# A change to a kernel

A Trainium2 kernel in Tile for eight cores. Each change is traced through the code before it is run; then its result is given, and at the end why.

## The inputs

From the reference program:

~~~python
D_MODEL = 1024
BATCH = 1
SEQ = 1024
DEPTH = 1
CTX_LEN = 256
GRID_W = 64
HEAD_DIM = 64
GQA_HEADS = 8
GQA_KV_HEADS = 2
GQA_GROUP = GQA_HEADS // GQA_KV_HEADS
DIFF_HEADS = 4
DIFF_V_DIM = 2 * HEAD_DIM
MIX_WIDTH = GQA_HEADS * HEAD_DIM + DIFF_HEADS * DIFF_V_DIM
A_Q_COLS = GQA_HEADS * HEAD_DIM
A_KV_COLS = GQA_KV_HEADS * HEAD_DIM
B_QK_COLS = DIFF_HEADS * 2 * HEAD_DIM
B_V_COLS = DIFF_HEADS * DIFF_V_DIM
QKV_COLS = A_Q_COLS + 2 * A_KV_COLS + 2 * B_QK_COLS + B_V_COLS
Q_BLOCK = 128
ROPE_THETA = 10000.0
N_EXPERTS = 32
TOP_K = 4
D_FF = D_MODEL
SWIGLU_ALPHA = 1.702
SWIGLU_LIMIT = 7.0
EXPERT_BLOCK = 128
N_MOD = 6
EPS = 1e-6
kernel_name = 'hybrid_gqa_diffattn_moe_dit_layer'
_drawn_inputs = setup_float32
def setup_float32(seed: int = 0) -> dict:
    key = jax.random.key(0)
    ks = jax.random.split(key, 21)
    f32 = jnp.float32
    nrm = lambda k, shape, s: jax.random.normal(k, shape, f32) * s
    return {
        'x': nrm(ks[0], (BATCH, SEQ, D_MODEL), 1.0),
        'c': nrm(ks[1], (BATCH, D_MODEL), 1.0),
        'ctx': nrm(ks[2], (BATCH, CTX_LEN, D_MODEL), 1.0),
        'c_ctx': nrm(ks[3], (D_MODEL,), 1.0),
        'w_ada': nrm(ks[4], (DEPTH, D_MODEL, N_MOD * D_MODEL), 0.5 * D_MODEL ** -0.5),
        'b_ada': nrm(ks[5], (DEPTH, N_MOD * D_MODEL), 0.02),
        'g_attn': 1.0 + nrm(ks[6], (DEPTH, D_MODEL), 0.05),
        'w_qkv': nrm(ks[7], (DEPTH, D_MODEL, QKV_COLS), D_MODEL ** -0.5),
        'gqa_q_norm': 1.0 + nrm(ks[8], (DEPTH, HEAD_DIM), 0.05),
        'gqa_k_norm': 1.0 + nrm(ks[9], (DEPTH, HEAD_DIM), 0.05),
        'diff_lambda': nrm(ks[10], (DEPTH, 4, HEAD_DIM), 0.1),
        'diff_subln': 1.0 + nrm(ks[11], (DEPTH, DIFF_V_DIM), 0.05),
        'w_o': nrm(ks[12], (DEPTH, MIX_WIDTH, D_MODEL), MIX_WIDTH ** -0.5),
        'g_ffn': 1.0 + nrm(ks[13], (DEPTH, D_MODEL), 0.05),
        'w_router': nrm(ks[14], (DEPTH, D_MODEL, N_EXPERTS), D_MODEL ** -0.5),
        'b_router': nrm(ks[15], (DEPTH, N_EXPERTS), 0.01),
        'w_in': nrm(ks[16], (DEPTH, N_EXPERTS, D_MODEL, 2 * D_FF), D_MODEL ** -0.5),
        'b_in': nrm(ks[17], (DEPTH, N_EXPERTS, 2 * D_FF), 0.02),
        'w_out': nrm(ks[18], (DEPTH, N_EXPERTS, D_FF, D_MODEL), D_FF ** -0.5),
        'b_out': nrm(ks[19], (DEPTH, N_EXPERTS, D_MODEL), 0.02),
        'g_final': 1.0 + nrm(ks[20], (D_MODEL,), 0.05),
    }
def setup_float32(seed=0):
    import zlib
    import numpy as np
    out = dict(_drawn_inputs(seed))
    spreads = {}
    factors = {'g_attn': 5.981,
     'gqa_q_norm': 8.0,
     'gqa_k_norm': 8.0,
     'diff_lambda': 3.655,
     'diff_subln': 3.831,
     'b_router': 21.079,
     'b_in': 23.407,
     'b_out': 29.661,
     'g_ffn': 3.292}
    for name, (base, spread) in spreads.items():
        noise = np.random.default_rng([zlib.crc32(name.encode()), seed]).standard_normal(out[name].shape)
        drawn = base * np.exp(spread * noise) if base else spread * noise
        out[name] = __import__('jax').numpy.asarray(drawn.astype(out[name].dtype))
    for name, factor in factors.items():
        out[name] = (out[name] * factor).astype(out[name].dtype)
    return out
def setup_inputs():
    return {k: jnp.asarray(v).astype(jnp.bfloat16) for k, v in setup_float32(0).items()}
~~~

## The kernel

This version passes the check below. Parts that the changes do not touch are left out, as marked.

~~~python
import math
import numpy as np
import concourse.bass as bass
from concourse import mybir
from concourse.engine_type import EngineType
F32 = mybir.dt.float32
BF = mybir.dt.bfloat16
FR = mybir.dt.float32r
F16 = mybir.dt.float16
U32 = mybir.dt.uint32
ALU = mybir.AluOpType
AF = mybir.ActivationFunctionType
AX = mybir.AxisListType
GROUPS = [list(range(8))]
EPS = 1e-6
CAP = 192
BLKS = [(0, 128), (128, 64)]
def input_shard_spec():
    ex = ("core_a", "core_b", "hbm")
    return {
        "w_in": (None, ex, None, None),
        "b_in": (None, ex, None),
        "w_out": (None, ex, None, None),
        "b_out": (None, ex, None),
    }
def _tables():
    rows = 1024 // 64
    row = np.repeat(np.arange(rows, dtype=np.float32), 64)
    col = np.tile(np.arange(64, dtype=np.float32), rows)
    inv = 10000.0 ** (-np.arange(16, dtype=np.float32) / 16)
    ang = np.stack([row[:, None] * inv, col[:, None] * inv], axis=1).astype(np.float32)
    cos, sin = np.cos(ang), np.sin(ang)
    c = np.stack([cos, cos], axis=2).reshape(1024, 64)
    s = np.stack([-sin, sin], axis=2).reshape(1024, 64)
    f = lambda a: a.reshape(8, 128, 64).transpose(1, 0, 2).reshape(128, 512)
    return np.concatenate([f(c), f(s)], axis=1).astype(np.float32)
def _consts():
    p = np.arange(128, dtype=np.float32)[:, None]
    return np.concatenate(
        [
            np.eye(128, dtype=np.float32),
            np.tile(np.arange(1, CAP + 1, dtype=np.float32)[None, :], (128, 1)),
# ... lines 43 to 45 left out
            np.tile(np.arange(8, dtype=np.float32)[None, :], (128, 1)),
# ... lines 47 to 50 left out
def kernel(tc, ins, outs):
    nc = tc.nc
    V, A, P, T, S = nc.vector, nc.scalar, nc.gpsimd, nc.tensor, nc.sync
# ... lines 54 to 60 left out
    NCST = 128 + CAP + 3 + 8 + 128
    modrow_d = nc.dram_tensor("modrow", [32, 128], F32)
    h2_d = nc.dram_tensor("h2all", [1024, 1024], BF)
    y_d = nc.dram_tensor("ypart", [1280, 1024], BF)
    with tc.sbuf_pool(name="arena", bufs=1) as ar, tc.sbuf_pool(name="sm", bufs=1) as sm, tc.sbuf_pool(
        name="wk", bufs=2
    ) as wk:
        def at(name, shape, dt, off):
            return ar.tile(shape, dt, name=name, tag=name, offset=off)
        x_sb = at("x_sb", [128, 10, 1024], BF, 0)
        xT = at("xT", [128, 8, 1280], FR, 20480)
        wx = at("wx", [128, 8, 448], FR, 61440)
        wcx = at("wcx", [128, 8, 384], FR, 75776)
        wq = at("wq", [128, 8, 448], BF, 88064)
        rows = at("rows", [128, 10, 448], F32, 95232)
        TC = at("TC", [128, 8, 2, 64], F32, 113152)
        TS = at("TS", [128, 8, 2, 64], F32, 117248)
# ... lines 78 to 82 left out
        vec = sm.tile([18, 128], BF, name="vec")
        vec2 = sm.tile([76, 128], BF, name="vec2")
        gq = sm.tile([128, 2, 64], BF, name="gq")
        idf = sm.tile([128, 128], F32, name="idf")
        xo = sm.tile([128, 1024], BF, name="xo")
        tabs = at("tabs", [128, 2, 8, 64], F32, 139776)
        cst = sm.tile([128, NCST - 128], F32, name="cst")
        dl = sm.tile([128, 4, 64], BF, name="dl")
        subg = sm.tile([128, 128], BF, name="subg")
        brt = sm.tile([128, 32], BF, name="brt")
        wrt = sm.tile([128, 8, 32], BF, name="wrt")
        idb = sm.tile([128, 128], BF, name="idb")
        idr = sm.tile([128, 128], FR, name="idr")
        idh = sm.tile([128, 128], F16, name="idh")
        trih = sm.tile([128, 128], F16, name="trih")
        onesh = sm.tile([128, 128], F16, name="onesh")
        half = sm.tile([128, 32], F32, name="half")
        zt = sm.tile([128, 1024], BF, name="zt")
        warm = sm.tile([128, 1], F32, name="warm")
        iota1 = cst[:, 0:CAP]
        pcol = cst[:, CAP : 1 + CAP]
        trash = [cst[:, 1 + CAP : 2 + CAP], cst[:, 2 + CAP : 3 + CAP]]
        jrow = cst[:, 3 + CAP : 11 + CAP]
        vcol = sm.tile([128, 76], F32, name="vcol")
        vc = sm.tile([128, 18], F32, name="vc")
        va = sm.tile([128, 10, 65], F16, name="va")
        vb = sm.tile([128, 10, 129], F16, name="vb")
        lam = sm.tile([128, 1], F32, name="lam")
        ss = sm.tile([128, 10], F32, name="ss")
        rs = sm.tile([128, 10], F32, name="rs")
        mods = sm.tile([128, 8, 5], F32, name="mods")
        m2r = sm.tile([4, 128], F32, name="m2r")
        av = sm.tile([128, 2, 8], F32, name="av")
        shh = sm.tile([128, 2, 8], F16, name="shh")
        bx = sm.tile([128, 448], F32, name="bx")
        bc = sm.tile([128, 384], F32, name="bc")
        s2 = sm.tile([128, 10, 2], F32, name="s2")
        r2 = sm.tile([128, 10, 2], F32, name="r2")
        mxp = sm.tile([128, 2, 8, 2], F32, name="mxp")
        mxb = sm.tile([128, 16 + 128], BF, name="mxb")
        m1x = sm.tile([128, 5], F32, name="m1x")
        def rsqrt(dst, src, n, scale):
            tmp = wk.tile([128, n], F32, name="rsq", tag=f"rsq{n}")
            V.tensor_scalar(tmp[:], src, scale, EPS, op0=ALU.mult, op1=ALU.add)
            P.tensor_tensor(dst, tmp[:], half[:, 0:n], ALU.pow)
# ... lines 128 to 137 left out
        def wchunk(e, kind, h):
            i = len(chunks)
            ct = at(f"wc{i}", [128, 8, 512] if kind < 2 else [128, 4, 1024], BF, 69632 + 8192 * (i % 10))
            if kind < 2:
                src = w_in[e, :, kind * 1024 + h * 512 : kind * 1024 + h * 512 + 512].rearrange("(k p) c -> p k c", p=128)
            else:
                src = w_out[e, h * 512 : h * 512 + 512, :].rearrange("(k p) c -> p k c", p=128)
            S.dma_start(out=ct[:], in_=src)
            chunks.append(ct)
            return ct
        def load_expert(e):
            d = {}
            for h in range(2):
                d[0, h] = wchunk(e, 0, h)
                d[1, h] = wchunk(e, 1, h)
            d[2, 0] = wchunk(e, 2, 0)
            d[2, 1] = wchunk(e, 2, 1)
            return d
        ORDER = {EngineType.PE, EngineType.Activation, EngineType.DVE, EngineType.SP}
        with tc.manual_schedule(engines=ORDER):
# ... lines 158 to 167 left out
            def wq_load(lo, w, src):
                return S.dma_start(out=wq[:, :, lo : lo + w], in_=wqv[:, :, bass.ds(src, w)])
            wq_load(64, 64, kv * 64 + 512)
            wq_load(192, 64, pid * 64 + 1280)
            S.dma_start(out=vec2[0:8, :], in_=ins["g_attn"][0].rearrange("(a b) -> a b", b=128))
            wq_load(256, 64, kv * 64 + 640)
            wq_load(320, 128, dh * 128 + 1792)
            V.memset(warm[:], 0.0)
            V.memset(s2[:], 1.0)
            A.activation(warm[:], warm[:], AF.Exp)
            P.memset(half[:], -0.5)
            P.memset(onesh[:], 1.0)
            for c in range(2):
                V.memset(qT[c][64:128, :].bitcast(F32), 0.0)
                P.memset(kT[c][64:128, :].bitcast(F32), 1.0)
            V.tensor_copy(idb[:], idf[:])
            V.tensor_copy(idr[:], idf[:])
            psa = tc.psum_pool(name="psa", bufs=1, reuse_waits="tile")
            pp = psa.__enter__()
            banks = dict(tp=(0, 1), mm=(2,), qkv=(3, 4), tq=(5, 6), sp=(0, 2), st=(4, 5, 6), po=(7,), a=(7,), b=(0, 1), h=(2, 3), c=(4,))
            turn = {}
            def pt_(name, shape, dt, tag):
                k = turn[tag] = turn.get(tag, -1) + 1
                bk = banks[tag]
                return pp.tile(shape, dt, name=f"{name}_{tag}{k}", tag=f"{name}_{tag}{k}", offset=2048 * bk[k % len(bk)])
            vps = pt_("vps", [128, 18], BF, "tp")
            T.transpose(vps[:], vec[:], idb[0:18, 0:18])
            V.tensor_copy(vc[:], vps[:])
            e1 = sm.tile([128, 16], F32, name="e1")
            A.activation(e1[:], vc[:, 0:16], AF.Exp, scale=-1.0)
            V.tensor_scalar(e1[:], e1[:], 1.0, None, op0=ALU.add)
            V.reciprocal(e1[:], e1[:])
            sf = sm.tile([128, 2, 8], F32, name="sf")
            V.tensor_tensor(sf[:].rearrange("p v k -> p (v k)"), vc[:, 0:16], e1[:], ALU.mult)
            sc4 = sm.tile([128, 8, 4], BF, name="sc4")
# ... lines 203 to 205 left out
            )
            mp = pt_("mp", [128, 2, 4], F32, "mm")
            for i in range(2):
                for k in range(8):
                    T.matmul(mp[:, i, :], wa1[:, k, i * 128 : i * 128 + 128], sc4[:, k, :], start=k == 0, stop=k == 7)
            m1s = sm.tile([128, 2, 4], F32, name="m1s")
            V.tensor_copy(m1s[:], mp[:])
            m1 = m1x[:, 0:4].rearrange("p (a b) -> p a b", a=2)
            V.tensor_tensor(m1, m1s[:, :, 0:2], m1s[:, :, 2:4], ALU.add)
            m1i = V.tensor_tensor(m1, m1, vc[:, 16:18].unsqueeze(2).to_broadcast([128, 2, 2]), ALU.add)
            scr = at("scr", [128, 1024], BF, 95232)
            A.activation(scr[:], xo[:], AF.Square, accum_out=m1x[:, 4:5])
# ... lines 218 to 221 left out
            tc.add_manual_dep(
# ... lines 223 to 235 left out
            S.dma_start(out=tabs[:], in_=tab[:, :].rearrange("p (a t f) -> p a t f", a=2, t=8))
            S.dma_start(out=vec2[8:12, :], in_=b_ada[bass.ds(pid * 512 + 2048, 512)].rearrange("(a b) -> a b", b=128))
            S.dma_start(out=vec2[12:76, :], in_=b_in.rearrange("e (a b) -> (e a) b", b=128))
            S.dma_start(out=wa2[:], in_=w_ada[:, bass.ds(pid * 512 + 2048, 512)].rearrange("(k p) c -> p k c", p=128))
            S.dma_start(out=cst[:], in_=cst_d[:, 128:NCST])
            S.dma_start(out=dl[:], in_=ins["diff_lambda"][0].partition_broadcast(128))
            S.dma_start(out=subg[:], in_=ins["diff_subln"][0].partition_broadcast(128))
            S.dma_start(out=brt[:], in_=ins["b_router"][0].partition_broadcast(128))
            S.dma_start(out=wrt[:], in_=ins["w_router"][0].rearrange("(k p) c -> p k c", p=128))
            P.memset(va[:, :, 64:65], 1.0)
            P.memset(vb[:, :, 128:129], 1.0)
            P.memset(mxb[:], 0.0)
            P.memset(zt[:], 0.0)
            P.tensor_copy(idh[:], idf[:])
            def xpose(t):
                tp = pt_("tp", [128, 8, 128], BF, "tp")
                for k in range(8):
                    T.transpose(tp[:, k, :], x_sb[:, t, k * 128 : k * 128 + 128], idb[:])
                (V.tensor_copy if t % 2 else A.copy)(xT[:, :, t * 128 : t * 128 + 128], tp[:])
            for t in range(2):
                xpose(t)
            for t in range(2):
                A.activation(scr[:], x_sb[:, t, :], AF.Square, accum_out=ss[:, t : t + 1])
            gps = pt_("gps", [128, 8], BF, "tp")
            T.transpose(gps[:], vec2[0:8, :], idb[0:8, 0:8])
            V.tensor_copy(vcol[:, 0:8], gps[:])
            md = sm.tile([128, 16, 2], F32, name="md")
            V.tensor_copy(md[:].rearrange("p (r i) v -> p r (i v)", i=2), mods[:, :, 0:4])
# ... lines 264 to 268 left out
            def bias(v, bt, c0):
                bp = pt_("bp", [128, 448], F32, "mm")
                for k in range(8):
                    T.matmul(
                        bp[:, 0 : 448 - c0],
                        shh[:, v, k : k + 1].to_broadcast([128, 128]),
                        wq[:, k, c0:448],
                        start=k == 0,
                        stop=k == 7,
                    )
                V.tensor_copy(bt[:], bp[:, 0 : 448 - c0]) if v else A.copy(bt[:], bp[:, 0 : 448 - c0])
            bias(1, bc, 64)
            for k in range(8):
                if k % 3 != 2:
                    A.mul(wcx[:, k, :], wq[:, k, 64:448], av[:, 1, k : k + 1])
                else:
                    V.tensor_scalar(wcx[:, k, :], wq[:, k, 64:448], av[:, 1, k : k + 1], None, op0=ALU.mult)
            bias(0, bx, 0)
            for k in range(8):
                if k < 2:
                    P.tensor_scalar(wx[:, k, :], wq[:, k, :], av[:, 0, k : k + 1], None, op0=ALU.mult)
                elif k < 5:
                    V.tensor_scalar(wx[:, k, :], wq[:, k, :], av[:, 0, k : k + 1], None, op0=ALU.mult)
                else:
                    A.mul(wx[:, k, :], wq[:, k, :], av[:, 0, k : k + 1])
            for g in range(2):
                P.tensor_tensor(
                    TC[:, :, g, :], tabs[:, 0], gq[:, g, :].unsqueeze(1).to_broadcast([128, 8, 64]), ALU.mult
                )
                for h in range(2):
                    for a in range(2):
                        lo, sw = a * 32 + h * 16, a * 32 + (1 - h) * 16
                        P.tensor_tensor(
                            TS[:, :, g, lo : lo + 16],
                            tabs[:, 1, :, lo : lo + 16],
                            gq[:, g, sw : sw + 16].unsqueeze(1).to_broadcast([128, 8, 16]),
                            ALU.mult,
                        )
            rv = rows[:].rearrange("p t (c f) -> p t c f", f=64)
            ev = [0]
            def heads_t(t0, t1, chs):
                n = t1 - t0
                for ch in chs:
                    tq = pt_("tq", [128, 512], F32, "tq")
                    for j in range(n):
                        T.matmul(tq[0:64, j * 128 : j * 128 + 128], qk[:, t0 + j, ch, :], idr[:], start=True, stop=True)
                    off = (t0 if ch % 2 else t0 - 2) * 128
                    dst = (kT if ch % 2 else qT)[ch // 2]
                    A.copy(dst[0:64, off : off + n * 128], tq[0:64, 0 : n * 128])
            def rope(t0, half_, tab_c, tab_s):
                c0 = 128 * half_
                t1_ = at(f"ropa{t0}{half_}", [128, 4, 128], F32, 12288 if half_ else (0, 4096)[t0 // 6])
                t2_ = at(f"ropb{t0}{half_}", [128, 4, 128], F32, 14336 if half_ else (2048, 6144)[t0 // 6])
                rr = rows[:, t0 : t0 + 4, c0 : c0 + 128]
                P.tensor_tensor(
# ... lines 324 to 328 left out
                if half_:
# ... lines 330 to 332 left out
                    for h in range(2):
                        for c in range(2):
                            V.tensor_tensor(o5[:, :, c, :, h, :], r5[:, :, c, :, 1 - h, :], s5[:, :, :, h, :], ALU.mult)
                else:
                    r5 = rr.rearrange("p t (b h f) -> p t b h f", h=2, f=16)
                    o5 = t2_[:].rearrange("p t (b h f) -> p t b h f", h=2, f=16)
# ... lines 339 to 347 left out
            jk = sm.tile([128, 64], F32, name="jk")
            def project(t):
                c0 = 64 if t < 2 else 0
                w = wcx if t < 2 else wx
                ps = pt_("ps", [128, 448], F32, "qkv")
                for k in range(8):
                    T.matmul(ps[:, 0 : 448 - c0], xT[:, k, t * 128 : t * 128 + 128], w[:, k, :], start=k == 0, stop=k == 7)
                V.scalar_tensor_tensor(
                    rows[:, t, c0:448],
                    ps[:, 0 : 448 - c0],
                    rs[:, t : t + 1],
                    (bc if t < 2 else bx)[:],
                    op0=ALU.mult,
                    op1=ALU.add,
# ... lines 362 to 364 left out
            def norms(t0, t1):
                rsqrt(
                    r2[:, t0:t1].rearrange("p a b -> p (a b)"),
                    s2[:, t0:t1].rearrange("p a b -> p (a b)"),
                    2 * (t1 - t0),
                    1.0 / 64,
                )
            def rope_b(t0):
                u = t0 - 2
                rope(t0, 1, tabs[:, 0, u : u + 4].unsqueeze(2).to_broadcast([128, 4, 2, 64]), tabs[:, 1, u : u + 4])
            def rope_a(t0):
                u = t0 - 2
                nv = rv[:, t0 : t0 + 4, 0:2, :]
                V.tensor_tensor(nv, nv, r2[:, t0 : t0 + 4].unsqueeze(3).to_broadcast([128, 4, 2, 64]), ALU.mult)
                rope(t0, 0, TC[:, u : u + 4], TS[:, u : u + 4])
            def values(t0, t1):
                P.tensor_copy(va[:, t0:t1, 0:64], rv[:, t0:t1, 4, :])
                A.copy(vb[:, t0:t1, 0:128], rows[:, t0:t1, 320:448])
            project(0)
            project(1)
# ... lines 385 to 400 left out
            project(4)
            vps2f = pt_("vps2f", [128, 68], F32, "mm")
            T.matmul(vps2f[:], vec2[:], idb[0:76, 8:76], start=True, stop=True)
            V.tensor_copy(vcol[:, 8:76], vps2f[:])
            mp2 = pt_("mp2", [128, 4, 2], F32, "mm")
            for i in range(4):
                for k in range(8):
                    T.matmul(mp2[:, i, :], wa2[:, k, i * 128 : i * 128 + 128], sc4[:, k, 0:4:2], start=k == 0, stop=k == 7)
            m2s = sm.tile([128, 4, 2], F32, name="m2s")
            V.tensor_copy(m2s[:], mp2[:])
            m2 = sm.tile([128, 4], F32, name="m2")
# ... lines 412 to 416 left out
            norms(2, 6)
            m2p = pt_("m2p", [4, 128], F32, "mm")
            T.transpose(m2p[:], m2[:], idf[:])
            V.tensor_copy(m2r[:], m2p[:])
# ... lines 421 to 434 left out
            send = [sm.tile([128, 8, w], F16, name=f"send{w}") for w in (64, 128)]
            recv = [sm.tile([128, 8, w], F16, name=f"recv{w}") for w in (64, 128)]
            order = [(1, 0), (1, 1), (0, 0), (0, 1)]
            pts = [at(f"pt{n}", [128, 10, 512], F16, 10240 * (n % 2)) for n in range(4)]
            def row_max(s, j):
                c, h = order[s]
                i = 4 * h + 2 * (j // 3)
                sp = pt_("sp", [128, 1024], F32, "sp")
                if j % 3 < 2:
                    q = i + j % 3
                    for n in range(2):
                        T.matmul(
                            sp[:, n * 512 : n * 512 + 512],
                            qT[c][:, q * 128 : q * 128 + 128],
                            kT[c][:, n * 512 : n * 512 + 512],
                            start=True,
                            stop=True,
                        )
                    V.tensor_reduce(mxp[:, c, q, 0:1], sp[:], axis=AX.X, op=ALU.max)
                else:
                    for n in range(2):
                        T.matmul(
                            sp[:, n * 256 : n * 256 + 256],
                            qT[c][:, (i + n) * 128 : (i + n) * 128 + 128],
                            kT[c][:, 1024:1280],
# ... lines 460 to 462 left out
                    V.tensor_reduce(
                        mxp[:, c, i : i + 2, 1],
                        sp[:, 0:512].rearrange("p (n f) -> p n f", n=2),
                        axis=AX.X,
                        op=ALU.max,
                    )
            def set_max(s):
                c, h = order[s]
                j = c * 8 + 4 * h
                V.tensor_tensor(
                    mxb[:, 64 + j : 68 + j], mxp[:, c, 4 * h : 4 * h + 4, 0], mxp[:, c, 4 * h : 4 * h + 4, 1], ALU.max
                )
                rp = pt_("rp", [128, 512], F32, "st")
                for n in range(4):
                    T.matmul(rp[:, n * 128 : n * 128 + 128], mxb[:, j + n : j + n + 128], idb[:], start=True, stop=True)
                A.mul(qT[c][64:65, h * 512 : h * 512 + 512], rp[64:65, :], -1.0)
            def weigh(s, kt):
                c, h = order[s]
                st = pt_("st", [128, 512], F32, "st")
                T.matmul(
                    st[:], kT[c][:, kt * 128 : kt * 128 + 128], qT[c][:, h * 512 : h * 512 + 512], start=True, stop=True
                )
                A.activation(pts[s][:, kt, :], st[:], AF.Exp, scale=0.125)
            def mix_v(s, i):
                c, h = order[s]
                v, dv = ((va, 64), (vb, 128))[c]
                po = pt_("po", [128, 129], F32, "po")
                for kt in range(10):
                    T.matmul(
                        po[:, 0 : dv + 1], pts[s][:, kt, i * 128 : i * 128 + 128], v[:, kt, :], start=kt == 0, stop=kt == 9
                    )
                rec = wk.tile([128, 1], F32, name="rec", tag="rec")
                V.reciprocal(rec[:], po[:, dv : dv + 1])
                V.tensor_scalar(send[c][:, 4 * h + i, :], po[:, 0:dv], rec[:], None, op0=ALU.mult)
            def exchange(c):
                with tc.collective(replica_groups=GROUPS, shared_outs=[recv[c][:]], sems=1) as cc:
                    inc = cc.remote_dma_broadcast_einops(
                        recv[c][:], send[c][:], remote_sem=cc.sems[0], rearrange="R p S f -> S p R f"
                    )
                    cc.wait_inc(cc.sems[0], inc, acquire=[recv[c][:]])
            mix = at("mix", [128, 1024], F16, 167584)
            mixT = at("mixT", [128, 8, 128], F16, 169632)
            dd = at("dd", [128, 4, 128], F32, 158368)
            sqd = at("sqd", [128, 4, 128], F32, 160416)
            s4 = sm.tile([128, 4], F32, name="s4")
            r4 = sm.tile([128, 4], F32, name="r4")
            A2 = rowb[:, 2, :]
            wrf = sm.tile([128, 8, 32], FR, name="wrf")
            def diff_mix():
                V.scalar_tensor_tensor(dd[:], recv[1][:, 1:8:2, :], lam[:], recv[1][:, 0:8:2, :], op0=ALU.mult, op1=ALU.add)
                for hh in range(4):
                    A.activation(sqd[:, hh, :], dd[:, hh, :], AF.Square, accum_out=s4[:, hh : hh + 1])
                rsqrt(r4[:], s4[:], 4, 1.0 / 128)
                V.tensor_scalar(r4[:], r4[:], 1.0 - (0.8 - 0.6 * math.exp(0.0)), None, op0=ALU.mult)
                for hh in range(4):
                    V.scalar_tensor_tensor(
                        mix[:, 512 + hh * 128 : 640 + hh * 128],
                        dd[:, hh, :],
                        r4[:, hh : hh + 1],
                        subg[:],
                        op0=ALU.mult,
                        op1=ALU.mult,
                    )
            pieces = [(s, j) for s in range(4) for j in range(6)]
            def more_max(n):
                for _ in range(n):
                    if pieces:
                        row_max(*pieces.pop(0))
# ... lines 531 to 533 left out
            values(6, 10)
            more_max(2)
            rope_a(6)
            more_max(2)
            heads_t(6, 10, (1, 0))
            S.dma_start(out=wo[:], in_=ins["w_o"][0].rearrange("(k p) c -> p k c", p=128))
            S.dma_start(
                out=rowb[:].rearrange("p a b -> p (a b)"),
                in_=modrow_d[:, :].flatten().partition_broadcast(128),
            )
            S.dma_start(out=gff[:], in_=ins["g_ffn"][0].partition_broadcast(128))
            S.dma_start(out=gfi[:], in_=ins["g_final"][:].partition_broadcast(128))
            S.dma_start(out=boutb[:], in_=b_out.partition_broadcast(128))
            S.dma_start(
                out=y_d[:, :].rearrange("(a p) d -> p a d", p=128), in_=zt[:].unsqueeze(1).to_broadcast([128, 10, 1024])
            )
            wts = [load_expert(0)]
            more_max(2)
            lp = sm.tile([128, 2, 64], F32, name="lp")
            ls = sm.tile([128, 2], F32, name="ls")
            set_max(0)
            more_max(2)
            lam_init = 0.8 - 0.6 * math.exp(0.0)
            for s in range(4):
                for kt in range(10):
                    weigh(s, kt)
                    if kt in (0, 1, 3, 4, 6, 7):
                        more_max(1)
                    if s < 3 and kt == 6:
                        set_max(s + 1)
                    if s > 0 and kt in (2, 4, 6, 8):
                        mix_v(s - 1, kt // 2 - 1)
                    if s == 0 and kt == 8:
                        V.tensor_tensor(lp[:], dl[:, 0:4:2, :], dl[:, 1:4:2, :], ALU.mult)
                        V.tensor_reduce(ls[:], lp[:], axis=AX.X, op=ALU.add)
                        A.activation(ls[:], ls[:], AF.Exp)
                        V.tensor_tensor(lam[:], ls[:, 1:2], ls[:, 0:1], ALU.subtract)
                        V.tensor_scalar(lam[:], lam[:], -lam_init, None, op0=ALU.add)
                if s == 2:
                    exchange(1)
                    V.scalar_tensor_tensor(A2, A2, 1.0, gff[:], op0=ALU.add, op1=ALU.mult)
                    P.tensor_copy(wrf[:], wrt[:])
            for i in range(4):
                mix_v(3, i)
            exchange(0)
            diff_mix()
            gtok = sm.tile([128, 8, 4], F32, name="gtok")
            h2 = at("h2", [128, 1024], FR, 154272)
            h2b = [at(f"h2b{n}", [128, 512], BF, 162464 + 1024 * n) for n in range(2)]
            h2T = at("h2T", [128, 8, 128], FR, 158368)
            pws = [pt_(f"pw{n}", [128, 512], F32, "b") for n in range(2)]
            def project_out(kk):
                mt = pt_("mt", [128, 4, 128], F16, "a")
                for k in range(4):
                    kx = 4 * kk + k
                    T.transpose(mt[:, k, :], mix[:, kx * 128 : kx * 128 + 128], idh[:])
                V.tensor_copy(mixT[:, 4 * kk : 4 * kk + 4], mt[:])
                for n in range(2):
                    for k in range(4 * kk, 4 * kk + 4):
                        T.matmul(
                            pws[n][:], mixT[:, k, :], wo[:, k, n * 512 : n * 512 + 512], start=k == 4, stop=k == 3
                        )
            project_out(1)
            A.copy(mix[:, 0:512].rearrange("p (r f) -> p r f", r=8), recv[0][:])
            project_out(0)
            s1 = sm.tile([128, 2], F32, name="s1")
            r1 = sm.tile([128, 1], F32, name="r1")
# ... lines 601 to 610 left out
            V.tensor_tensor(xa[:, 512:1024], x1[:, 512:1024], A2[:, 512:1024], ALU.mult)
            lg = pt_("lg", [128, 32], F32, "c")
            for n in range(2):
                sl = slice(n * 512, n * 512 + 512)
                V.scalar_tensor_tensor(h2[:, sl], xa[:, sl], r1[:], rowb[:, 1, sl], op0=ALU.mult, op1=ALU.add)
                A.copy(h2b[n][:], h2[:, sl].bitcast(F32))
            for n in range(2):
                ht = pt_("ht", [128, 4, 128], F32, "h")
                for k in range(4):
                    kx = 4 * n + k
                    T.matmul(ht[:, k, :], h2[:, kx * 128 : kx * 128 + 128], idr[:], start=True, stop=True)
                (V.tensor_copy if n else A.copy)(h2T[:, 4 * n : 4 * n + 4], ht[:])
                for k in range(4 * n, 4 * n + 4):
                    T.matmul(lg[:], h2T[:, k, :], wrf[:, k, :], start=k == 0, stop=k == 7)
            def gather_h(n):
                sl = slice(n * 512, n * 512 + 512)
                with tc.collective(replica_groups=GROUPS, shared_outs=[h2_d[:, sl]], sems=1) as cc:
                    inc = cc.remote_dma_broadcast_einops(
                        h2_d[:, sl], h2b[n][:], remote_sem=cc.sems[0], repeat="R p f -> S (R p) f"
                    )
                    cc.wait_inc(cc.sems[0], inc, acquire=[h2_d[:, sl]])
            gather_h(0)
            lgs = sm.tile([128, 32], F32, name="lgs")
            V.tensor_tensor(lgs[:], lg[:], brt[:], ALU.add)
            m8 = sm.tile([128, 8], F32, name="m8")
            V.max(m8[:], lgs[:])
            ngm = sm.tile([128, 1], F32, name="ngm")
            V.tensor_scalar(ngm[:], m8[:, 0:1], -1.0, None, op0=ALU.mult)
            ex = sm.tile([128, 32], F32, name="ex")
            A.activation(ex[:], lgs[:], AF.Exp, bias=ngm[:])
            gsum = sm.tile([128, 1], F32, name="gsum")
            V.scalar_tensor_tensor(ex[:], lgs[:], m8[:, 3:4], ex[:], op0=ALU.is_ge, op1=ALU.mult, accum_out=gsum[:])
            V.reciprocal(gsum[:], gsum[:])
            V.tensor_scalar(ex[:], ex[:], gsum[:], None, op0=ALU.mult)
            with tc.collective(replica_groups=GROUPS, shared_outs=[gtok[:]], sems=1) as cc:
                inc = cc.remote_dma_broadcast_einops(
                    gtok[:], ex[:], remote_sem=cc.sems[0], rearrange="R p (S e) -> S p R e", sizes=dict(e=4)
                )
                cc.wait_inc(cc.sems[0], inc, acquire=[gtok[:]])
            gather_h(1)
            psa.__exit__(None, None, None)
            ptok = sm.tile([128, 8, 4], F32, name="ptok")
            mskh = sm.tile([128, 8, 4], F16, name="mskh")
            meta = sm.tile([128, 8, 4, 3], F16, name="meta")
            P.tensor_copy(trih[:], cst[:, 11 + CAP : 139 + CAP])
            P.tensor_copy(meta[:, :, :, 0], pcol.unsqueeze(2).to_broadcast([128, 8, 4]))
            P.tensor_copy(meta[:, :, :, 1], jrow.unsqueeze(2).to_broadcast([128, 8, 4]))
            with tc.psum_pool(name="ps4", bufs=1, reuse_waits="tile") as pp:
                V.tensor_scalar(mskh[:], gtok[:], 0.0, None, op0=ALU.is_gt)
                V.tensor_copy(meta[:, :, :, 2], gtok[:])
                cp = pp.tile([128, 8, 4], F32, name="cp")
                T.matmul(cp[:], trih[:], mskh[:], start=True, stop=False)
                for j in range(7):
                    T.matmul(
                        cp[:, j + 1 : 8, :],
                        onesh[:],
                        mskh[:, j : j + 1, :].to_broadcast([128, 7 - j, 4]),
                        start=False,
                        stop=j == 6,
                    )
                V.tensor_tensor(ptok[:], cp[:], mskh[:], ALU.mult)
        wts += [load_expert(e) for e in range(1, 4)]
        with tc.psum_pool(name="ps5", bufs=2, reuse_waits="tile") as pp, tc.psum_pool(
            name="ps5b", bufs=3, reuse_waits="tile"
        ) as pf:
            nslot = [0]
            def ew(name, shape, dt, off):
                nslot[0] += 1
                return at(f"{name}_{nslot[0]}", shape, dt, off)
            def dispatch(e):
                b = e % 2
                base = 154272 if b else 0
                sh = ew("S", [128, 8, CAP], F16, base)
                V.tensor_tensor(
                    sh[:],
                    iota1.unsqueeze(1).to_broadcast([128, 8, CAP]),
                    ptok[:, :, e : e + 1].to_broadcast([128, 8, CAP]),
                    ALU.is_equal,
                )
                r = []
                for bi, (b0, bn) in enumerate(BLKS):
                    mpp = pp.tile([128, 3], F32, name="mpp", tag="mpp")
                    for j in range(8):
                        T.matmul(mpp[0:bn, :], sh[:, j, b0 : b0 + bn], meta[:, j, e, :], start=j == 0, stop=j == 7)
                    ms = wk.tile([128, 3], F32, name="ms", tag=f"ms{bi}")
                    V.tensor_copy(ms[0:bn], mpp[0:bn])
                    idf_ = wk.tile([128, 2], F32, name="idx_f", tag=f"idxf{bi}")
                    V.scalar_tensor_tensor(
                        idf_[0:bn, 0:1], ms[0:bn, 1:2], 128.0, ms[0:bn, 0:1], op0=ALU.mult, op1=ALU.add
                    )
                    ig = wk.tile([128, 1], U32, name="ig", tag=f"ig{bi}")
                    V.tensor_scalar(ig[0:bn], idf_[0:bn, 0:1], -1.0, 0.0, op0=ALU.add, op1=ALU.max)
                    xg = ew("xg", [128, 1024], BF, base + 3072 + 2048 * bi)
                    P.indirect_dma_start(
                        out=xg[0:bn, :],
                        out_offset=None,
                        in_=h2_d[:, :],
                        in_offset=bass.IndirectOffsetOnAxis(ap=ig[0:bn, 0:1], axis=0),
                    )
                    V.scalar_tensor_tensor(
                        idf_[0:bn, 1:2], ms[0:bn, 0:1], 0.0, trash[bi][0:bn], op0=ALU.is_equal, op1=ALU.mult
                    )
                    isx = wk.tile([128, 1], U32, name="isx", tag=f"isx{bi}")
                    V.scalar_tensor_tensor(
                        isx[0:bn], idf_[0:bn, 0:1], -1.0, idf_[0:bn, 1:2], op0=ALU.add, op1=ALU.add
                    )
                    r.append((ms, isx, xg))
                return base, r
            def ffn(e, wt, disp):
                base, r = disp
                xgT = ew("xgT", [128, 8, CAP], BF, base + 7168)
                for kk in range(2):
                    tpx = pp.tile([128, 4, CAP], BF, name="tpx", tag="tpx")
                    for k in range(4):
                        for bi, (b0, bn) in enumerate(BLKS):
                            kx = kk * 4 + k
                            T.transpose(tpx[:, k, b0 : b0 + bn], r[bi][2][0:bn, kx * 128 : kx * 128 + 128], idb[0:bn, 0:bn])
                    (A.copy if kk else V.tensor_copy)(xgT[:, kk * 4 : kk * 4 + 4, :], tpx[:])
                act = ew("act", [128, 8, CAP], BF, base + 10240)
                for f in range(8):
                    h, fo = f // 4, (f % 4) * 128
                    hp = pf.tile([128, 2, CAP], F32, name="hp", tag="hp")
# ... lines 733 to 737 left out
                    xgl = wk.tile([128, CAP], F32, name="xgl")
# ... lines 739 to 741 left out
                    xl = wk.tile([128, CAP], F32, name="xl")
                    V.tensor_scalar(xl[:], hp[:, 1, :], bl1[:, e * 8 + f : e * 8 + f + 1], 8.0, op0=ALU.add, op1=ALU.min)
                    th = wk.tile([128, CAP], F32, name="th")
                    A.activation(th[:], xgl[:], AF.Tanh, scale=0.851)
                    tt = wk.tile([128, CAP], F32, name="tt")
                    V.scalar_tensor_tensor(tt[:], th[:], 1.0, xgl[:], op0=ALU.add, op1=ALU.mult)
                    V.scalar_tensor_tensor(act[:, f, :], xl[:], -6.0, tt[:], op0=ALU.max, op1=ALU.mult)
                for bi, (b0, bn) in enumerate(BLKS):
# ... lines 750 to 752 left out
                    for n in range(2):
                        sl = slice(n * 512, n * 512 + 512)
                        yp = pp.tile([128, 512], F32, name="yp", tag="mpp")
# ... lines 756 to 761 left out
                        )
                        A.mul(yb[0:bn, sl], ys[0:bn, sl], ms[0:bn, 2:3])
                    P.indirect_dma_start(
                        out=y_d[:, :],
                        out_offset=bass.IndirectOffsetOnAxis(ap=isx[0:bn, 0:1], axis=0),
                        in_=yb[0:bn, :],
                        in_offset=None,
                        compute_op=ALU.add,
                    )
            bl1 = sm.tile([128, 32], F32, name="bl1")
            V.tensor_scalar(
                bl1[:].rearrange("p (e f) -> p e f", e=4),
                vcol[:, 12:76].rearrange("p (e g f) -> p e g f", e=4, g=2)[:, :, 1, :],
                1.0,
                None,
                op0=ALU.add,
            )
            disp = dispatch(0)
            for e in range(4):
                nxt = dispatch(e + 1) if e < 3 else None
                ffn(e, wts[e], disp)
                disp = nxt
        sq9 = at("sq9", [128, 1024], F32, 0)
        s9 = sm.tile([128, 2], F32, name="s9")
        with tc.psum_pool(name="ps6", bufs=2, reuse_waits="tile") as pp:
            yrs = [at(f"yr{n}", [128, 8, 512], BF, 20480 + 8192 * n) for n in range(2)]
            with tc.collective(replica_groups=GROUPS, shared_outs=[y[:] for y in yrs], sems=2) as cc:
                incs = [
                    cc.remote_dma_broadcast_einops(
                        yrs[n][:],
                        y_d[0:1024, n * 512 : n * 512 + 512],
                        remote_sem=cc.sems[n],
                        rearrange="R (S p) f -> S p R f",
                        sizes=dict(p=128),
                    )
                    for n in range(2)
# ... lines 798 to 800 left out
            for n in range(2):
                sl = slice(n * 512, n * 512 + 512)
                yf = pp.tile([128, 512], F32, name="yf", tag="yf")
# ... lines 804 to 810 left out
            r9 = sm.tile([128, 1], F32, name="r9")
# ... lines 812 to 828 left out
~~~

## The check

Each version is built for the chip and then run in the instruction-level simulator with its race detector on. The run must end, and the outputs must be finite and agree with the reference within bounds. A version can fail by a data race, a semaphore race, a deadlock, NaN or inf, wrong values, a read of memory that it has not written, or a refusal by the build. The simulator fills memory that was never written with NaN and refuses most reads of bytes that still belong to an earlier tile. Tile gives a tile its slot at its first write; tiles of one tag take their slots in the order in which the code first writes them, while other ready work may be reordered; a deadlock over slots is found when the kernel is built.

## Change 1, to the kernel above

~~~diff
--- before.py
+++ after.py
@@ -177,6 +177,7 @@
             A.activation(warm[:], warm[:], AF.Exp)
             P.memset(half[:], -0.5)
             P.memset(onesh[:], 1.0)
+            P.memset(zt[:], 0.0)
             for c in range(2):
                 V.memset(qT[c][64:128, :].bitcast(F32), 0.0)
                 P.memset(kT[c][64:128, :].bitcast(F32), 1.0)
@@ -184,7 +185,7 @@
             V.tensor_copy(idr[:], idf[:])
             psa = tc.psum_pool(name="psa", bufs=1, reuse_waits="tile")
             pp = psa.__enter__()
-            banks = dict(tp=(0, 1), mm=(2,), qkv=(3, 4), tq=(5, 6), sp=(0, 2), st=(4, 5, 6), po=(7,), a=(7,), b=(0, 1), h=(2, 3), c=(4,))
+            banks = dict(tp=(0, 1), mm=(2, 7), qkv=(3, 4), tq=(5, 6), sp=(0, 2), st=(4, 5, 6), po=(7,), pe=(0, 1, 2, 3), a=(7,), b=(0, 1), h=(2, 3), c=(4,))
             turn = {}
             def pt_(name, shape, dt, tag):
                 k = turn[tag] = turn.get(tag, -1) + 1
@@ -242,16 +243,18 @@
             S.dma_start(out=subg[:], in_=ins["diff_subln"][0].partition_broadcast(128))
             S.dma_start(out=brt[:], in_=ins["b_router"][0].partition_broadcast(128))
             S.dma_start(out=wrt[:], in_=ins["w_router"][0].rearrange("(k p) c -> p k c", p=128))
+            S.dma_start(
+                out=y_d[:, :].rearrange("(a p) d -> p a d", p=128), in_=zt[:].unsqueeze(1).to_broadcast([128, 10, 1024])
+            )
             P.memset(va[:, :, 64:65], 1.0)
             P.memset(vb[:, :, 128:129], 1.0)
             P.memset(mxb[:], 0.0)
-            P.memset(zt[:], 0.0)
             P.tensor_copy(idh[:], idf[:])
             def xpose(t):
                 tp = pt_("tp", [128, 8, 128], BF, "tp")
                 for k in range(8):
                     T.transpose(tp[:, k, :], x_sb[:, t, k * 128 : k * 128 + 128], idb[:])
-                (V.tensor_copy if t % 2 else A.copy)(xT[:, :, t * 128 : t * 128 + 128], tp[:])
+                (V.tensor_copy if t in (1, 4, 8) else A.copy)(xT[:, :, t * 128 : t * 128 + 128], tp[:])
             for t in range(2):
                 xpose(t)
             for t in range(2):
@@ -483,17 +486,27 @@
                     st[:], kT[c][:, kt * 128 : kt * 128 + 128], qT[c][:, h * 512 : h * 512 + 512], start=True, stop=True
                 )
                 A.activation(pts[s][:, kt, :], st[:], AF.Exp, scale=0.125)
+            late = []
+            pos = []
             def mix_v(s, i):
                 c, h = order[s]
                 v, dv = ((va, 64), (vb, 128))[c]
-                po = pt_("po", [128, 129], F32, "po")
+                if s == 3:
+                    po = pt_("po", [128, 129], F32, "pe")
+                else:
+                    if not pos:
+                        pos.append(pt_("po", [128, 3, 129], F32, "po"))
+                    po = pos[0][:, (4 * s + i) % 3, :]
                 for kt in range(10):
                     T.matmul(
                         po[:, 0 : dv + 1], pts[s][:, kt, i * 128 : i * 128 + 128], v[:, kt, :], start=kt == 0, stop=kt == 9
                     )
                 rec = wk.tile([128, 1], F32, name="rec", tag="rec")
                 V.reciprocal(rec[:], po[:, dv : dv + 1])
-                V.tensor_scalar(send[c][:, 4 * h + i, :], po[:, 0:dv], rec[:], None, op0=ALU.mult)
+                late.append((send[c][:, 4 * h + i, :], po[:, 0:dv], rec[:]))
+            def scale_out():
+                while late:
+                    A.mul(*late.pop(0))
             def exchange(c):
                 with tc.collective(replica_groups=GROUPS, shared_outs=[recv[c][:]], sems=1) as cc:
                     inc = cc.remote_dma_broadcast_einops(
@@ -508,12 +521,13 @@
             r4 = sm.tile([128, 4], F32, name="r4")
             A2 = rowb[:, 2, :]
             wrf = sm.tile([128, 8, 32], FR, name="wrf")
-            def diff_mix():
+            def diff_stats():
                 V.scalar_tensor_tensor(dd[:], recv[1][:, 1:8:2, :], lam[:], recv[1][:, 0:8:2, :], op0=ALU.mult, op1=ALU.add)
                 for hh in range(4):
                     A.activation(sqd[:, hh, :], dd[:, hh, :], AF.Square, accum_out=s4[:, hh : hh + 1])
                 rsqrt(r4[:], s4[:], 4, 1.0 / 128)
-                V.tensor_scalar(r4[:], r4[:], 1.0 - (0.8 - 0.6 * math.exp(0.0)), None, op0=ALU.mult)
+            def diff_mix():
+                V.tensor_scalar(r4[:], r4[:], 1.0 - lam_init, None, op0=ALU.mult)
                 for hh in range(4):
                     V.scalar_tensor_tensor(
                         mix[:, 512 + hh * 128 : 640 + hh * 128],
@@ -544,39 +558,40 @@
             S.dma_start(out=gff[:], in_=ins["g_ffn"][0].partition_broadcast(128))
             S.dma_start(out=gfi[:], in_=ins["g_final"][:].partition_broadcast(128))
             S.dma_start(out=boutb[:], in_=b_out.partition_broadcast(128))
-            S.dma_start(
-                out=y_d[:, :].rearrange("(a p) d -> p a d", p=128), in_=zt[:].unsqueeze(1).to_broadcast([128, 10, 1024])
-            )
             wts = [load_expert(0)]
             more_max(2)
             lp = sm.tile([128, 2, 64], F32, name="lp")
             ls = sm.tile([128, 2], F32, name="ls")
             set_max(0)
-            more_max(2)
             lam_init = 0.8 - 0.6 * math.exp(0.0)
             for s in range(4):
                 for kt in range(10):
                     weigh(s, kt)
-                    if kt in (0, 1, 3, 4, 6, 7):
+                    if s == 0 or kt in (0, 2, 3, 5, 7, 8):
                         more_max(1)
-                    if s < 3 and kt == 6:
+                    if (s, kt) in ((0, 8), (1, 5), (2, 5)):
                         set_max(s + 1)
+                    if kt in (3, 5, 7, 9):
+                        scale_out()
                     if s > 0 and kt in (2, 4, 6, 8):
                         mix_v(s - 1, kt // 2 - 1)
-                    if s == 0 and kt == 8:
+                    if s == 1 and kt == 8:
                         V.tensor_tensor(lp[:], dl[:, 0:4:2, :], dl[:, 1:4:2, :], ALU.mult)
                         V.tensor_reduce(ls[:], lp[:], axis=AX.X, op=ALU.add)
                         A.activation(ls[:], ls[:], AF.Exp)
                         V.tensor_tensor(lam[:], ls[:, 1:2], ls[:, 0:1], ALU.subtract)
                         V.tensor_scalar(lam[:], lam[:], -lam_init, None, op0=ALU.add)
+                    if (s, kt) == (3, 6):
+                        diff_stats()
                 if s == 2:
                     exchange(1)
                     V.scalar_tensor_tensor(A2, A2, 1.0, gff[:], op0=ALU.add, op1=ALU.mult)
                     P.tensor_copy(wrf[:], wrt[:])
+            diff_mix()
             for i in range(4):
                 mix_v(3, i)
+                scale_out()
             exchange(0)
-            diff_mix()
             gtok = sm.tile([128, 8, 4], F32, name="gtok")
             h2 = at("h2", [128, 1024], FR, 154272)
             h2b = [at(f"h2b{n}", [128, 512], BF, 162464 + 1024 * n) for n in range(2)]
@@ -619,9 +634,9 @@
                 for k in range(4):
                     kx = 4 * n + k
                     T.matmul(ht[:, k, :], h2[:, kx * 128 : kx * 128 + 128], idr[:], start=True, stop=True)
-                (V.tensor_copy if n else A.copy)(h2T[:, 4 * n : 4 * n + 4], ht[:])
-                for k in range(4 * n, 4 * n + 4):
-                    T.matmul(lg[:], h2T[:, k, :], wrf[:, k, :], start=k == 0, stop=k == 7)
+                V.tensor_copy(h2T[:, 4 * n : 4 * n + 4], ht[:])
+            for k in range(8):
+                T.matmul(lg[:], h2T[:, k, :], wrf[:, k, :], start=k == 0, stop=k == 7)
             def gather_h(n):
                 sl = slice(n * 512, n * 512 + 512)
                 with tc.collective(replica_groups=GROUPS, shared_outs=[h2_d[:, sl]], sems=1) as cc:
@@ -650,6 +665,8 @@
             gather_h(1)
             psa.__exit__(None, None, None)
             ptok = sm.tile([128, 8, 4], F32, name="ptok")
+            iota_h = sm.tile([128, CAP], F16, name="iota_h")
+            P.tensor_copy(iota_h[:], iota1)
             mskh = sm.tile([128, 8, 4], F16, name="mskh")
             meta = sm.tile([128, 8, 4, 3], F16, name="meta")
             P.tensor_copy(trih[:], cst[:, 11 + CAP : 139 + CAP])
@@ -681,12 +698,8 @@
                 b = e % 2
                 base = 154272 if b else 0
                 sh = ew("S", [128, 8, CAP], F16, base)
-                V.tensor_tensor(
-                    sh[:],
-                    iota1.unsqueeze(1).to_broadcast([128, 8, CAP]),
-                    ptok[:, :, e : e + 1].to_broadcast([128, 8, CAP]),
-                    ALU.is_equal,
-                )
+                for j in range(8):
+                    V.tensor_scalar(sh[:, j, :], iota_h[:], ptok[:, j, e : e + 1], None, op0=ALU.is_equal)
                 r = []
                 for bi, (b0, bn) in enumerate(BLKS):
                     mpp = pp.tile([128, 3], F32, name="mpp", tag="mpp")
~~~

### Trace

**1. The hunks, in order.**
- `zt` memset moves earlier on Pool.
- `banks`: `mm` becomes (2, 7), and a new tag `pe` gets (0, 1, 2, 3).
- The zeroing DMA of `y_d` moves earlier on the SP queue, and `xpose` splits its copies differently between V and A.
- `mix_v`: for s < 3 there is one tile `[128, 3, 129]` in bank 7; for s = 3 it uses tag `pe`. The scaling is deferred through `late` to `A.mul`.
- `diff_mix` splits into `diff_stats` and `diff_mix`.
- The attention loop has a new schedule for `more_max`, `set_max`, `scale_out`, `lam` and `diff_stats`; `diff_mix` moves before `mix_v(3, i)`.
- Router: both `ht` copies go on V, and the `lg` matmuls follow both.
- Dispatch: `iota_h` (F16, 192 wide) and eight `tensor_scalar` compares.

**2. Zeroing `y_d`.** Is `zt` written before the DMA reads it? `P.memset(zt[:], 0.0)` now precedes the DMA by a long way in the code, and the RAW edge is tracked across Pool and SP. The DMA waits on nothing later, so it cannot block the SP queue for ever. The next accesses to `y_d` are the accumulating scatters in `ffn`. The Trainium skill's DMA page warns that such an accumulate needs the earlier DMA's semaphore; the order through `y_d[:, :]` is a tracked dependency on the same tensor, now with more distance.

**3. `mm` in bank 7.** Printed order: `mp` k=0 bank 2, `bp` (v=1) k=1 bank 7, `bp` (v=0) k=2 bank 2. Later `vps2f`, `mp2` and `m2p` alternate too, unless unseen lines add tiles. The largest is 448 × 4 = 1792 bytes, inside one bank. Each has its evacuating copy directly after it. Bank 7's other users, `po` and `a`, start in s = 1 and in `project_out`, after those readers in code order, so no slot wait points forward.

**4. `xpose`.** t = 1, 4, 8 go to V, the rest to A; each is a legal PSUM read into SBUF, and every t still gets exactly one copy.

**5. The shared `po` tile.** Size: 3 × 129 × 4 = 1548 bytes, one bank. Index `(4 * s + i) % 3` gives 0, 1, 2, 0 for s = 0; 1, 2, 0, 1 for s = 1; 2, 0, 1, 2 for s = 2.

Does `start=kt == 0` damage a neighbour? By the Trainium skill's PSUM page it clears bits over the whole bank, not data. Each ten-matmul group finishes before the next starts on PE, so no open sum loses its bits.

Can PE write one third while V or A reads another, a collision by bank? In s = 1: at kt 2, matmuls and reciprocal; at kt 3, `scale_out`; at kt 4, the next matmuls. Both readers precede the next writer in code order, and within one tensor any same-bank pair of two engines is serialized. V's reciprocal and A's multiply are themselves ordered through `rec`. The use of one tile rather than several is what puts these pairs under that tracking.

**6. `late` and `rec`.** `rec` has two slots. The reciprocal at kt 2 is consumed at kt 3, that of kt 8 at kt 9; for s = 3 `scale_out` runs after every `mix_v`. No third `rec` is written with an older one pending. `A.mul` with a `[128, 1]` fp32 scale matches the form already used for `wx`, and an F16 SBUF output is legal.

Is `send[1]` complete at `exchange(1)`? Its last entry is `mix_v(1, 3)` at s = 2, kt 8, scaled at kt 9, before `if s == 2: exchange(1)`. `send[0]` ends with the last `scale_out` before `exchange(0)`. Both are complete.

**7. Row maxima.** Visible pops before `set_max(0)`: 2 + 2 + 2 = 6, the six pieces of s = 0. Then s = 0 pops once per kt: at kt 8 the count is 15, and `set_max(1)` needs 12. After s = 0 it is 16. In s = 1, kt 0, 2, 3, 5 bring it to 20 before `set_max(2)`, which needs 18. After s = 1 it is 22; s = 2 kt 0, 2 reach 24 before `set_max(3)`. `row_max` stands before `set_max` within the same kt. Row 64 of `qT` for a half is filled only after that half's pieces, and before its first `weigh`. Unseen pops could only raise these counts.

**8. `pts` and `pe`.** `pts[2]` reuses `pts[0]`'s bytes; the last reader `mix_v(0, 3)` is at s = 1, kt 8, before `weigh(2, 0)`. Likewise `pts[1]` ends at s = 2, kt 8. The `pe` tiles take banks 0 to 3 after all 24 `sp` pieces are reduced, and are read before `pws` (0, 1) and `ht` (2, 3) are written. Bank 7's `mt` follows the last `po` reader at s = 3, kt 9.

**9. `diff_stats` at (3, 6).** Inputs: `lam` is written at (1, 8), and `recv[1]` is acquired in `exchange(1)` after s = 2. V may stall there, but the exchange depends on nothing V or A does later, on any core, so no cycle forms.

Does `dd` (158368 to 160416), now written before `weigh(3, 7)`, lie on live `qT` or `kT`? Their offsets are left out. The two pairs need 2 × 4096 + 2 × 5120 = 18432 bytes if as wide as their indices, and the printed gap from the end of `TS` (121344) to `tabs` (139776) is exactly 18432. That fits but is inference. `pts` stays below 20480 and expert 0's chunks below 118784. `mix` at 167584 is likewise clear of them.

`lam_init` is bound before either call, and 1 − `lam_init` equals the old factor. `r4` is scaled after the Pool power by a tracked dependency.

**10. Router.** `h2T` overlays `dd` and `sqd`, whose last accesses are in `diff_mix` and `diff_stats`, earlier. The eight `lg` matmuls form one group, k = 0 starting and k = 7 stopping, in bank 4. The sum is unchanged.

**11. Dispatch.** `iota_h` is written by Pool from `cst` before `dispatch(0)`; 1 to 192 are exact in F16. `ptok[:, j, e : e + 1]` is a `[128, 1]` fp32 scalar, and the Trainium skill's VectorE page lets the stream and scalar dtypes differ, with fp32 arithmetic. All eight `sh[:, j, :]` are written before the matmuls. An unselected token has 0, which matches no entry. Growth is 384 bytes; the full total cannot be formed.

**12. Weighing.** No fault was followed to a failure. The riskiest new access is PE writing one third of bank 7 while V or A reads another; the single tile from `pos.append(...)`, together with `scale_out()` at kt 3, 5, 7, 9, closes it. The remaining doubt is the unprinted offsets near `dd` and the space total. The forecast is that it will pass.

Verdict before the run: it passes the check (chance of passing: 86 in 100).

### Result

The version passed the check.

## Why change 1 passed

A near version read memory that it had not written, or went out of bounds:

~~~text
concourse.bass_interp.WorkerFailure: Worker process crashed during simulation: 2 (exit code 1), 3 (exit code 1), 4 (exit code 1), 5 (exit code 1), 7 (exit code 1), 8 (exit code 1)
Worker 2 raised RuntimeError: Attempt to read data for sbuf tensor zt_135 (id: 38) accessed memory that's uninitialized
(The other workers' errors are in this exception's `raised`, and on stderr.)
~~~

From that version to this one:

~~~diff
--- before.py
+++ after.py
@@ -178,4 +178,5 @@
             P.memset(half[:], -0.5)
             P.memset(onesh[:], 1.0)
+            P.memset(zt[:], 0.0)
             for c in range(2):
                 V.memset(qT[c][64:128, :].bitcast(F32), 0.0)
@@ -249,5 +250,4 @@
             P.memset(vb[:, :, 128:129], 1.0)
             P.memset(mxb[:], 0.0)
-            P.memset(zt[:], 0.0)
             P.tensor_copy(idh[:], idf[:])
             def xpose(t):
~~~

The easiest place to break was the `y_d` zeroing DMA. Change 1 moves it up, to just before `P.memset(va[:, :, 64:65], 1.0)`. Its source is `zt[:].unsqueeze(1).to_broadcast([128, 10, 1024])`, and the only printed writer of `zt` is `P.memset(zt[:], 0.0)`.

The line that keeps it right is that memset in its new place, after `P.memset(onesh[:], 1.0)`. The write is then traced before the DMA, so the read depends on it across Pool and SP.

In the near version the memset still stood after `P.memset(mxb[:], 0.0)`, below the moved DMA. When the DMA was traced, `zt` had no earlier write to wait for. A write that comes later in the code can only be held behind the read; it cannot supply it. Worker 2's message says so: `sbuf tensor zt_135` "accessed memory that's uninitialized". The other workers' errors are not printed; likely the same.

The two versions differ only in that memset's position. The deciding rule, that a read depends only on writes before it in the code, comes from how Tile tracks accesses; the message confirms its effect. In the passing kernel before change 1, the DMA stood far below the memset, and that order protected it.

On a chip. No chip run of this version is shown, and a pass in the simulator leaves that open.

The trace in hindsight. The forecast was right. Step 2 decided it: it asked "Is `zt` written before the DMA reads it?" and closed it with the moved memset, the line the near run isolates. Step 12 ranked bank 7 as riskiest instead; no printed run tests that choice.

Recounted and correct: 1548 bytes for the shared `po` tile; piece counts 6, 15, 16, 20, 22 and 24; `dd` from 158368 to 160416; the gap of 18432; 384 bytes for `iota_h`.

Step 9 rested on an inference about the left-out `qT` and `kT` offsets, and steps 3 and 7 allowed for unseen lines. The pass settles, for the simulator, the doubts about `dd` and about space.

To carry over. When a change moves a DMA earlier, find every write of its source tile and check that the write also stands before the DMA in the code; a memset left below it gives the read nothing to wait for.
